# A change to a kernel

A Trainium2 kernel in Tile for eight cores. Each change is traced through the code before it is run; then its result is given, and at the end why.

## The inputs

From the reference program:

~~~python
D_MODEL = 1024
BATCH = 1
SEQ = 512
DEPTH = 1
CHUNK = 64
Q_BLOCK = 128
PLE_DIM = 256
EPS = 1e-6
NEG_INF = -1e30
MLA_HEADS = 8
MLA_Q_RANK = 256
MLA_KV_RANK = 128
MLA_NOPE = 64
MLA_ROPE = 32
MLA_QK = MLA_NOPE + MLA_ROPE
MLA_V = 64
ROPE_THETA = 10000.0
DIFF_HEADS = 4
DIFF_QK = 64
DIFF_V = 2 * DIFF_QK
MIX_WIDTH = MLA_HEADS * MLA_V + DIFF_HEADS * DIFF_V
NUM_BUCKETS = 32
MAX_DISTANCE = 1024
D_FF = 2816
CONV_WIDTH = 3
OFF_Q_LAT = 0
OFF_KV_LAT = OFF_Q_LAT + MLA_Q_RANK
OFF_K_ROPE = OFF_KV_LAT + MLA_KV_RANK
OFF_DIFF_Q = OFF_K_ROPE + MLA_ROPE
OFF_DIFF_K = OFF_DIFF_Q + DIFF_HEADS * 2 * DIFF_QK
OFF_DIFF_V = OFF_DIFF_K + DIFF_HEADS * 2 * DIFF_QK
IN_COLS = OFF_DIFF_V + DIFF_HEADS * DIFF_V
kernel_name = 'hybrid_mla_diffattn_convffn_ple'
~~~

The reference program's inputs, by name, type and shape, before any split over the cores:

~~~text
x: bfloat16 [1, 512, 1024]
p: bfloat16 [1, 1, 512, 256]
attn_norm_g: bfloat16 [1, 1024]
w_in: bfloat16 [1, 1024, 1952]
q_lat_norm_g: bfloat16 [1, 256]
w_uq: bfloat16 [1, 256, 768]
kv_lat_norm_g: bfloat16 [1, 128]
w_ukv: bfloat16 [1, 128, 1024]
mla_q_norm_g: bfloat16 [1, 96]
mla_k_norm_g: bfloat16 [1, 96]
diff_q_norm_g: bfloat16 [1, 64]
diff_k_norm_g: bfloat16 [1, 64]
lambda_q1: bfloat16 [1, 64]
lambda_k1: bfloat16 [1, 64]
lambda_q2: bfloat16 [1, 64]
lambda_k2: bfloat16 [1, 64]
diff_out_norm_g: bfloat16 [1, 128]
rel_bias: bfloat16 [32, 4]
w_out: bfloat16 [1, 1024, 1024]
ffn_norm_g: bfloat16 [1, 1024]
w_gate: bfloat16 [1, 1024, 2816]
w_up: bfloat16 [1, 1024, 2816]
conv_w: bfloat16 [1, 3, 2816]
conv_b: bfloat16 [1, 2816]
w_down: bfloat16 [1, 2816, 1024]
ple_norm_g: bfloat16 [1, 1024]
w_ple_gate: bfloat16 [1, 1024, 1024]
w_ple_proj: bfloat16 [1, 256, 1024]
~~~

## The kernel

This version passes the check below. Parts that the changes do not touch are left out, as marked.

~~~python
import math
import numpy as np
import concourse.bass as bass
from concourse import mybir
from concourse.libnrt import PhysicalAddress
from concourse.replica_groups import get_dma_mask_from_physical, logical_to_physical_core_id
G8 = [list(range(8))]
BF = mybir.dt.bfloat16
F32 = mybir.dt.float32
F16 = mybir.dt.float16
A = mybir.ActivationFunctionType
O = mybir.AluOpType
X = mybir.AxisListType.X
AX = ("core_a", "core_b", "hbm")
PAIR = ("core_a", "core_b")
EPS = 1e-6
SY = mybir.DependencyInfo(mybir.DependencyClass.Sync, mybir.DependencyReason.DATA)
NS = mybir.DependencyInfo(mybir.DependencyClass.NoSync, mybir.DependencyReason.DATA)
NEG = -1e30
LAM_INIT = 0.2
BW = 736
XS = 1.0 / 16
def input_shard_spec():
    return {
        "p": (None, None, AX, None),
        "w_uq": (None, None, PAIR),
        "w_ukv": (None, None, PAIR),
        "rel_bias": (None, PAIR),
        "w_gate": (None, None, AX),
        "w_up": (None, None, AX),
        "conv_w": (None, None, AX),
        "conv_b": (None, AX),
        "w_down": (None, AX, None),
    }
def _bucket(rel):
    nb, me = 16, 8
    n = np.abs(rel)
    nf = np.maximum(n, 1).astype(np.float32)
    large = me + (np.log(nf / np.float32(me)) / np.float32(math.log(1024 / me)) * np.float32(nb - me)).astype(np.int32)
    large = np.minimum(large, nb - 1)
    return (rel > 0).astype(np.int32) * nb + np.where(n < me, n, large)
def _consts():
    ident = np.eye(128, dtype=np.float32)
# ... lines 44 to 51 left out
    def cs(pos):
        ang = pos.astype(np.float32)[..., None] * inv
        c, s = np.cos(ang), np.sin(ang)
        return np.concatenate([c, c, -s, s], axis=-1).astype(np.float32)
    kt = cs(np.arange(512).reshape(4, 128).T).reshape(128, 256)
    qt = []
# ... lines 58 to 65 left out
    bf = np.concatenate([anti, blk, mask], axis=1)
    return ident, bf, pair, kt, np.stack(qt), oh
def kernel(tc, ins, outs):
    import contextlib
    import ml_dtypes
    nc = tc.nc
    v, s, g, pe, sp = nc.vector, nc.scalar, nc.gpsimd, nc.tensor, nc.sync
# ... lines 73 to 81 left out
    with contextlib.ExitStack() as st:
        W = st.enter_context(tc.sbuf_pool(name="w", bufs=1))
        R2 = st.enter_context(tc.sbuf_pool(name="rot", bufs=3))
        PS = st.enter_context(tc.psum_pool(name="ps", bufs=1))
        def nosync(a, b):
            tc.add_manual_dep(a.ins, b.ins.name, NS, reason="order")
        def T(name, shape, dt=BF, tag=None):
            return W.tile(shape, dt, name=name, tag=tag or name)
        def bank(name, slot, dt=F32):
            return PS.tile([128, 512 if dt == F32 else 1024], dt, name=name, tag="bank%d" % slot)
        def warm(n, slot, after=None, N=512):
            w = bank("warm", slot)
            with tc.high_priority(offset=-3000):
                for _ in range(n):
                    m_ = pe.matmul(w[:, 0:N], lhsT=wz[:, 0:128], rhs=wz[:, 0:N], start=True, stop=True)
                    if after is not None:
                        nosync(m_, after)
        x2d = ins["x"][0]
        w_in = ins["w_in"][0].rearrange("(k p) c -> p k c", p=128)
        identt = T("ident", [128, 128])
        sp.dma_start(out=identt[:], in_=c_id[:])
        ident = identt[:]
        x_sb = [T("x_sb%d" % t, [128, 1024], tag="A%d" % t) for t in range(4)]
        for t in range(2):
            sp.dma_start(out=x_sb[t][:], in_=x2d[128 * t:128 * t + 128, :])
        vp1 = T("vp1", [8, 128])
        s.dma_start(out=vp1[:], in_=ins["attn_norm_g"][0].rearrange("(k p) -> k p", p=128))
        pid = sp.partition_id()
        par = sp.snap(pid & 1)
        hj = sp.snap((pid >> 1) & 3)
        for t in range(2, 4):
            sp.dma_start(out=x_sb[t][:], in_=x2d[128 * t:128 * t + 128, :])
        def rows(name, n):
            return ins[name][0].rearrange("(k p) -> k p", p=128) if n > 1 else ins[name][0].unsqueeze(0)
        vp2 = T("vp2", [6, 128])
        g.dma_start(out=vp2[0:2, :], in_=rows("q_lat_norm_g", 2))
# ... lines 118 to 123 left out
        ohs = T("ohs", [32, BW])
        sp.dma_start(out=ohs[:], in_=c_oh[bass.ds(par, 1)].rearrange("a b c -> (a b) c"))
        w_lat = [T("w_lat%d" % h, [128, 4, 416]) for h in range(2)]
        wv = T("wv", [128, 8, 128])
# ... lines 128 to 133 left out
        sp.dma_start(out=w_ukv[:], in_=ins["w_ukv"][0])
        sp.dma_start(out=w_uq[:], in_=ins["w_uq"][0].rearrange("(k p) c -> p k c", p=128))
        ktab = T("ktab", [128, 256], F32)
        sp.dma_start(out=ktab[:], in_=c_kt[:])
        qtab = T("qtab", [128, 128], F32)
        sp.dma_start(out=qtab[:], in_=c_qt[bass.ds(par, 1)].rearrange("a p c -> (a p) c"))
        sp.dma_start(out=wk[:], in_=w_in[:, :, bass.ds(hj * 128 + 928, 128)])
        gq = T("gq", [128, 96])
        gk = T("gk", [128, 96])
        g.dma_start(out=gk[:], in_=ins["mla_k_norm_g"][0].partition_broadcast(128))
        g.dma_start(out=gq[:], in_=ins["mla_q_norm_g"][0].partition_broadcast(128))
        wz = T("wz", [128, 512])
        v.memset(wz[:], 0.0)
        epsb = T("epsb", [128, 1], F32)
        v.memset(epsb[:], EPS)
        epsx = T("epsx", [128, 1], F32)
        v.memset(epsx[:], EPS * XS * XS)
        scb = T("scb", [128, 2], F32)
        v.memset(scb[:, 0:1], -0.5 * math.log(96.0))
        v.memset(scb[:, 1:2], -0.5 * math.log(64.0))
        ones = T("ones", [128, 2])
        v.memset(ones[:, 0:1], 1.0)
        v.memset(ones[:, 1:2], 0.5)
        onef = T("onef", [1, 1], F32)
        v.memset(onef[:], 1.0)
        fin = [[T("fin%d%d" % (H, c), [128, 1024]) for c in range(2)] for H in range(2)]
        for f_ in fin[0] + fin[1]:
            v.memset(f_[:], 0.0)
        qdz = [T("qdz%d" % m, [128, 256]) for m in range(2)]
        for q_ in qdz:
            g.memset(q_[:], 0.0)
        gpar = g.partition_id()
        parg = g.snap(gpar & 1)
        mhalf = T("mhalf", [128, 1], F32)
        g.memset(mhalf[:], -0.5)
        gqr = T("gqr", [1, 96], F32)
        g.memset(gqr[:], 1.0)
        ssx = T("ssx", [128, 4], F32)
        ax = T("ax", [128, 4], F32)
        xT = [T("xT%d" % u, [128, 8, 256], F16) for u in range(2)]
        xq = [T("xq%d" % u, [128, 8, 128], F16) for u in range(2)]
        ET = mybir.EngineType
        region = tc.manual_schedule(engines={ET.PE, ET.DVE, ET.Activation, ET.Pool})
        region.__enter__()
        junk = [T("junk%d" % e, [128, 1024]) for e in range(2)]
        xd, xa = [None] * 4, [None] * 4
        ND = 5
        def sumsq(t):
            s.activation(junk[0][:], x_sb[t][:], A.Square, accum_out=ssx[:, t:t + 1])
        def sumsq_d(t):
            v.scalar_tensor_tensor(junk[1][:], x_sb[t][:], 1.0, x_sb[t][:], O.mult, O.mult, accum_out=ssx[:, t:t + 1])
        def tr(t):
            xd[t] = bank("xd", t, BF)
            xa[t] = bank("xa", 4 + t % 2, BF)
            for k in range(8):
                o, c = (xd[t], k) if k < ND else (xa[t], k - ND)
                pe.transpose(o[:, 128 * c:128 * c + 128], x_sb[t][:, 128 * k:128 * k + 128], ident)
        def dummy(n, N=512):
            for _ in range(n):
                pe.matmul(wbank[:, 0:N], lhsT=wz[:, 0:128], rhs=wz[:, 0:N], start=True, stop=True)
        def evac_d(t):
            v.tensor_tensor(xT[t // 2][:, 0:ND, 128 * (t % 2):128 * (t % 2) + 128], xd[t][:, 0:128 * ND].rearrange("p (k r) -> p k r", r=128), vc1[:, 0:ND].unsqueeze(2).to_broadcast([128, ND, 128]), O.mult)
        def evac_a(t):
            for k in range(ND, 8):
                s.activation(xT[t // 2][:, k, 128 * (t % 2):128 * (t % 2) + 128], xa[t][:, 128 * (k - ND):128 * (k - ND) + 128], A.Copy, scale=vc1[:, k:k + 1])
        def halves(a, n):
            return a.rearrange("p k (c i) -> p k c i", i=n)
        def pick(u):
            for t in range(2):
                g.tensor_copy(
                    halves(xq[u][:, :, 64 * t:64 * t + 64], 32),
                    halves(xT[u][:, :, 128 * t:128 * t + 128], 64)[:, :, :, bass.ds(parg * 32, 32)],
                )
        selb = T("selb", [128, 64])
        g.tensor_copy(selb[:].rearrange("p (c i) -> p c i", i=32), ident.rearrange("p (c i) -> p c i", i=64)[:, :, bass.ds(parg * 32, 32)])
        self_ = T("self", [128, 64], F32)
        g.tensor_copy(self_[:], selb[:])
        identf = T("identf", [128, 128], F32)
        g.tensor_copy(identf[:], ident)
        wbank = bank("warm", 7)
        dummy(5)
        vp1p = bank("vc1p", 6, BF)
        pe.transpose(vp1p[:, 0:8], vp1[:], ident[0:8, 0:8])
        vc1 = T("vc1", [128, 8], F32)
        v.tensor_scalar(vc1[:], vp1p[:, 0:8], XS, None, O.mult)
        id16t = T("id16", [128, 128], F16)
        id16 = id16t[:]
        dummy(1)
        tr(0)
        sumsq(0)
        evac_d(0)
        dummy(1)
        tr(1)
        evac_a(0)
        evac_d(1)
        dummy(1)
        tr(2)
        evac_a(1)
        evac_d(2)
        pick(0)
        dummy(1, 256)
        tr(3)
        evac_a(2)
        evac_d(3)
        evac_a(3)
        pick(1)
        brow = T("brow", [1, BW])
        for h in range(2):
            bps = bank("bps", (0, 7)[h])
            pe.matmul(bps[0:1, 0:BW // 2], lhsT=rb[:], rhs=ohs[:, h * BW // 2:(h + 1) * BW // 2], start=True, stop=True)
            s.activation(brow[:, h * BW // 2:(h + 1) * BW // 2], bps[0:1, 0:BW // 2], A.Copy)
        v.tensor_copy(id16t[:], ident)
        sumsq_d(2)
        sumsq(1)
        sumsq_d(3)
        lnx = T("lnx", [128, 4], F32)
        se128 = T("se128", [128, 4], F32)
        g.tensor_scalar(se128[:], ssx[:], 128 * EPS * XS * XS / 1024, 128 * EPS * EPS * XS * XS, O.mult, O.add)
        se64 = T("se64", [128, 4])
        g.tensor_scalar(se64[:], ssx[:], 64 * EPS * XS * XS / 1024, 64 * EPS * EPS * XS * XS, O.mult, O.add)
        bd = nc.dram_tensor("bias_scratch", [1, BW], BF)
        sp.dma_start(out=bd[:, :], in_=brow[:])
        sp.dma_start(out=wq[:], in_=w_in[:, :, bass.ds(hj * 128 + 416, 128)])
        sp.dma_start(out=wv[:], in_=w_in[:, :, bass.ds(hj * 128 + 1440, 128)])
        cb = T("cb", [128, 512])
        sp.dma_start(out=cb[:], in_=c_bf[:])
        anti, blk, maskr = cb[:, 0:128], cb[:, 128:256], cb[:, 256:512]
        bias = T("bias", [128, 768])
        for u in range(2):
            K = 256 + 256 * u
            for c in range(4):
                sp.dma_start(out=bias[32 * c:32 * c + 32, 256 * u:256 * u + K], in_=bass.AP(bd, 256 * (1 - u) + 64 * c, [[1, 32], [1, K]]))
        vp3 = T("vp3", [16, 128])
        sp.dma_start(out=vp3[0:8, :], in_=rows("ffn_norm_g", 8))
        sp.dma_start(out=vp3[8:16, :], in_=rows("ple_norm_g", 8))
        cw = T("cw", [4, 352])
        sp.dma_start(out=cw[0:3, :], in_=ins["conv_w"][0])
        sp.dma_start(out=cw[3:4, :], in_=ins["conv_b"][0:1, :])
        lv = T("lv", [128, 4, 64])
        for i, nm_ in enumerate(("lambda_q1", "lambda_k1", "lambda_q2", "lambda_k2")):
            sp.dma_start(out=lv[:, i, :], in_=ins[nm_][0].partition_broadcast(128))
        w_g = T("w_g", [128, 8, 352])
        w_u = T("w_u", [128, 8, 352])
        for wt, nm_ in ((w_g, "w_gate"), (w_u, "w_up")):
            for h in range(2):
                sp.dma_start(out=wt[:, 4 * h:4 * h + 4, :], in_=ins[nm_][0].rearrange("(k p) c -> p k c", p=128)[:, 4 * h:4 * h + 4, :])
        p_sb = T("p_sb", [64, 256])
        sp.dma_start(out=p_sb[:], in_=ins["p"][0, 0])
        w_out = [T("w_out%d" % h, [128, 4, 1024]) for h in range(2)]
        wo = ins["w_out"][0].rearrange("(k p) c -> p k c", p=128)
        for kt in range(8):
            sp.dma_start(out=w_out[kt // 4][:, kt % 4, :], in_=wo[:, kt, :])
        xr = T("xr", [128, 512])
        pairM = T("pairM", [128, 128], F32)
        kAB = T("kAB", [128, 4, 2, 32], F32)
        qAB = T("qAB", [128, 2, 2, 32], F32)
        def rope_table(tab, src, gg, n):
            sv = src[:].rearrange("p (t a h i) -> p t a h i", a=2, h=2, i=16)
            g.tensor_tensor(tab[:, :, 0, :], src[:].rearrange("p (t a i) -> p t a i", a=2, i=32)[:, :, 0, :], gg[:, 64:96].unsqueeze(1).to_broadcast([128, n, 32]), O.mult)
            for h in range(2):
                g.tensor_tensor(tab[:, :, 1, 16 * h:16 * h + 16], sv[:, :, 1, h, :], gg[:, 80 - 16 * h:96 - 16 * h].unsqueeze(1).to_broadcast([128, n, 16]), O.mult)
        g.tensor_tensor(gqr[:, 0:64], gq[0:1, 0:64], gk[0:1, 0:64], O.mult)
        rope_table(kAB, ktab, gk, 4)
        zk = [bank("zk%d" % u, 1 + u) for u in range(2)]
        for h in range(2):
            if h == 1:
                vc2p = bank("vc2p", 6, BF)
                pe.transpose(vc2p[:, 0:6], vp2[:], ident[0:6, 0:6])
            for u in range(2):
                for k in range(4):
                    pe.matmul(zk[u][:, 0:256], lhsT=w_lat[h][:, k, 256:384], rhs=xT[u][:, 4 * h + k, :], start=(h == 0 and k == 0), stop=(h == 1 and k == 3))
        vc2 = T("vc2", [128, 6], F32)
        v.tensor_copy(vc2[:], vc2p[:, 0:6])
        rps = bank("rps", 3)
        for t in range(4):
            for k in range(8):
                pe.matmul(rps[:, 32 * t:32 * t + 32], lhsT=xT[t // 2][:, k, 128 * (t % 2):128 * (t % 2) + 128], rhs=w_lat[k // 4][:, k % 4, 384:416], start=(k == 0), stop=(k == 7))
        zq = bank("zq", 5)
        def zq_mm(u):
            for i in range(2):
                for k in range(8):
                    pe.matmul(zq[:, 256 * i + 128 * u:256 * i + 128 * u + 128], lhsT=w_lat[k // 4][:, k % 4, 128 * i:128 * i + 128], rhs=xq[u][:, k, :], start=(k == 0), stop=(k == 7))
        gdqk = T("gdqk", [128, 1], F32)
        g.tensor_tensor(gdqk[:], vc2[:, 4:5], vc2[:, 5:6], O.mult)
        god = T("god", [128, 1], F32)
        g.tensor_scalar(god[:], vc2[:, 3:4], 1.0 - LAM_INIT, 1.0, O.mult, O.mult)
        zkT = T("zkT", [128, 512], F16)
        sqk = T("sqk", [128, 512])
        for u in range(2):
            v.tensor_scalar(zkT[:, 256 * u:256 * u + 256], zk[u][:, 0:256], vc2[:, 2:3], None, O.mult)
            s.activation(sqk[:, 256 - 256 * u:512 - 256 * u], zk[1 - u][:, 0:256], A.Square)
        s.activation(lnx[:], ssx[:], A.Ln, bias=epsx[:], scale=XS * XS / 1024)
        s.activation(ax[:], lnx[:], A.Exp, scale=-0.5)
        zq_mm(0)
        mps = [bank("mps0", 4), bank("mps1", 6)]
        mkv = [d[:].rearrange("p (t m c) -> p t m c", m=2, c=128) for d in mps]
        for t in range(4):
            pe.matmul(mps[t // 2][:, 256 * (t % 2):256 * (t % 2) + 256], lhsT=zkT[:, 128 * t:128 * t + 128], rhs=w_ukv[:], start=True, stop=True)
        ssp = bank("ssp", 0)
        pe.matmul(ssp[:, 0:4], lhsT=identf[:], rhs=se128[:], start=True, stop=False)
        for t in range(4):
            pe.matmul(ssp[:, t:t + 1], lhsT=sqk[:, 128 * t:128 * t + 128], rhs=ones[:, 0:1], start=False, stop=(t == 3))
        gqp = bank("gqp", 7)
        pe.matmul(gqp[0:96, 0:1], lhsT=gqr[:], rhs=onef[:], start=True, stop=True)
        msq = T("msq", [128, 8, 64], F32)
        for h in range(2):
            s.activation(msq[:, 4 * h:4 * h + 4, :], mkv[h][:, :, :, 0:64].rearrange("p t m c -> p (t m) c"), A.Square)
        krs = T("krs", [128, 4, 32], F32)
        v.tensor_tensor(krs[:], rps[:, 0:128].rearrange("p (t c) -> p t c", c=32), ax[:].unsqueeze(2).to_broadcast([128, 4, 32]), O.mult)
        krq = T("krq", [128, 4, 32], F32)
        krA = T("krA", [128, 4, 32], F32)
        krB = T("krB", [128, 4, 32], F32)
        g.tensor_tensor(krA[:], krs[:], kAB[:, :, 0, :], O.mult)
        for h in range(2):
            g.tensor_tensor(krB[:, :, 16 * h:16 * h + 16], krs[:, :, 16 - 16 * h:32 - 16 * h], kAB[:, :, 1, 16 * h:16 * h + 16], O.mult)
        g.tensor_tensor(krA[:], krA[:], krB[:], O.add)
        rope_table(qAB, qtab, gq, 2)
        lnl = T("lnl", [128, 6], F32)
        sl_ = T("sl", [128, 6], F32)
        sl2 = T("sl2", [128, 6], F32)
        s.activation(lnl[:, 0:4], ssp[:, 0:4], A.Ln, scale=1.0 / 128)
        s.activation(sl2[:, 0:4], lnl[:, 0:4], A.Exp, scale=-1.0)
        s.activation(sl_[:, 0:4], lnl[:, 0:4], A.Exp, scale=-0.5)
        zq_mm(1)
        mss = T("mss", [128, 12], F32)
        mssv = mss[:].rearrange("p (t m) -> p t m", m=2)
        mln = T("mln", [128, 12], F32)
        mrs = T("mrs", [128, 12], F32)
        mrv = mrs[:].rearrange("p (t m) -> p t m", m=2)
        mrl = T("mrl", [128, 6, 2], F32)
        mrlf = mrl[:].rearrange("p t m -> p (t m)")
        krss = T("krss", [128, 4], F32)
        gqk = T("gqk", [96, 1], F32)
        v.tensor_tensor(krq[:], krs[:], krs[:], O.mult)
        v.tensor_reduce(krss[:], krq[:], X, O.add)
        v.tensor_copy(gqk[:], gqp[0:96, 0:1])
        v.tensor_reduce(mss[:, 0:8], msq[:], X, O.add)
        v.tensor_tensor(mssv[:, 0:4], mssv[:, 0:4], sl2[:, 0:4].unsqueeze(2).to_broadcast([128, 4, 2]), O.mult)
        v.tensor_tensor(mssv[:, 0:4], mssv[:, 0:4], krss[:].unsqueeze(2).to_broadcast([128, 4, 2]), O.add)
        s.activation(mln[:, 0:8], mss[:, 0:8], A.Ln, bias=epsb[:], scale=1.0 / 96)
        s.activation(mrs[:, 0:8], mln[:, 0:8], A.Exp, scale=-0.5)
        zqT = T("zqT", [128, 512], F16)
        for i in range(2):
            v.tensor_scalar(zqT[:, 256 * i:256 * i + 256], zq[:, 256 * i:256 * i + 256], vc2[:, i:i + 1], None, O.mult)
        qd = bank("qd", 2)
        for u in range(2):
            for k in range(8):
                pe.matmul(qd[:, 128 * u:128 * u + 128], lhsT=wq[:, k, :], rhs=xq[u][:, k, :], start=(k == 0), stop=(k == 7))
        mq = bank("mq", 7)
        for u in range(2):
            for i in range(2):
                pe.matmul(mq[:, 192 * u:192 * u + 192], lhsT=zqT[:, 256 * i + 128 * u:256 * i + 128 * u + 128], rhs=w_uq[:, i, :], start=(i == 0), stop=(i == 1))
        kd = bank("kd", 1)
        def kd_mm(u):
            for k in range(8):
                pe.matmul(kd[:, 256 * u:256 * u + 256], lhsT=wk[:, k, :], rhs=xT[u][:, k, :], start=(k == 0), stop=(k == 7))
        kd_mm(0)
        qraw = mq[:, 0:384].rearrange("p (t d) -> p t d", d=96)
        qmn = T("qmn", [128, 4, 96], F16)
        qrr = T("qrr", [128, 2, 2, 32], F32)
        qA = T("qA", [128, 2, 2, 32], F32)
        qB = T("qB", [128, 2, 2, 32], F32)
        mqsq = T("mqsq", [128, 384], F32)
        kmn = T("kmn", [128, 4, 2, 96], F16)
        vm = T("vm", [128, 4, 2, 64])
        dsq = T("dsq", [128, 256])
        s.activation(dsq[:], qd[:, 0:256], A.Square)
        sqq = T("sqq", [128, 512])
        s.activation(sqq[:], zq[:], A.Square)
        v.tensor_tensor(mrl[:, 0:4], mrv[:, 0:4], sl_[:, 0:4].unsqueeze(2).to_broadcast([128, 4, 2]), O.mult)
        g.tensor_tensor(kmn[:, :, :, 64:96], krA[:].unsqueeze(2).to_broadcast([128, 4, 2, 32]), mrv[:, 0:4].unsqueeze(3).to_broadcast([128, 4, 2, 32]), O.mult)
        for h in range(2):
            v.tensor_tensor(kmn[:, 2 * h:2 * h + 2, :, 0:64], mkv[h][:, :, :, 0:64], mrl[:, 2 * h:2 * h + 2, :].unsqueeze(3).to_broadcast([128, 2, 2, 64]), O.mult)
        v.tensor_copy(qrr[:].rearrange("p u m d -> p (u m) d"), qraw[:, :, 64:96])
        for h in range(2):
            v.tensor_tensor(vm[:, 2 * h:2 * h + 2], mkv[h][:, :, :, 64:128], sl_[:, 2 * h:2 * h + 2].unsqueeze(2).unsqueeze(3).to_broadcast([128, 2, 2, 64]), O.mult)
        s.activation(qmn[:, :, 0:64], qraw[:, :, 0:64], A.Copy)
        s.activation(mqsq[:], mq[:, 0:384], A.Square)
        g.tensor_tensor(qA[:], qrr[:], qAB[:, :, 0, :].unsqueeze(2).to_broadcast([128, 2, 2, 32]), O.mult)
        for h in range(2):
            g.tensor_tensor(qB[:, :, :, 16 * h:16 * h + 16], qrr[:, :, :, 16 - 16 * h:32 - 16 * h], qAB[:, :, 1, 16 * h:16 * h + 16].unsqueeze(2).to_broadcast([128, 2, 2, 16]), O.mult)
        g.tensor_tensor(qmn[:, :, 64:96], qA[:].rearrange("p u m d -> p (u m) d"), qB[:].rearrange("p u m d -> p (u m) d"), O.add)
        ssq = bank("ssq", 3)
        for t in range(2):
            pe.matmul(ssq[64 * t:64 * t + 64, 0:2], lhsT=self_[:], rhs=se128[:].rearrange("p (u t) -> p t u", t=2)[:, t], start=True, stop=False)
        for u in range(2):
            for i in range(2):
                pe.matmul(ssq[:, u:u + 1], lhsT=sqq[:, 256 * i + 128 * u:256 * i + 128 * u + 128], rhs=ones[:, 1:2], start=False, stop=(u == 1 and i == 1))
        dqp = bank("dqp", 0)
        pe.matmul(dqp[:, 0:256], lhsT=blk, rhs=dsq[:], start=True, stop=False)
        for u in range(2):
            for t in range(2):
                c = 128 * u + 64 * t
                pe.matmul(dqp[:, c:c + 64], lhsT=se64[:, 2 * u + t:2 * u + t + 1].to_broadcast([128, 128]), rhs=selb[:], start=False, stop=(u == 1 and t == 1))
        kmT = T("kmT", [96, 2, 512], F16)
        ktp = bank("ktp", 7, F16)
        for t in range(4):
            for m in range(2):
                pe.transpose(ktp[0:96, 512 * m + 128 * t:512 * m + 128 * t + 128], kmn[:, t, m, :], id16)
        dsk = T("dsk", [128, 512])
        dkp = bank("dkp", 3)
        def dk_sq(u):
            s.activation(dsk[:, 256 * u:256 * u + 256], kd[:, 256 * u:256 * u + 256], A.Square)
        def dk_mm(u):
            pe.matmul(dkp[:, 256 * u:256 * u + 256], lhsT=blk, rhs=dsk[:, 256 * u:256 * u + 256], start=True, stop=False)
            for t in range(2 * u, 2 * u + 2):
                pe.matmul(dkp[:, 128 * t:128 * t + 128], lhsT=se64[:, t:t + 1].to_broadcast([128, 128]), rhs=ident, start=False, stop=(t == 2 * u + 1))
# ... lines 441 to 446 left out
        def dk_r(u):
            c = slice(256 * u, 256 * u + 256)
            s.activation(rdk[:, c], dkp[:, c], A.Ln, scale=1.0 / 64)
            s.activation(rdk[:, c], rdk[:, c], A.Exp, scale=-0.5)
        def dk_T(u):
            c = slice(256 * u, 256 * u + 256)
            v.tensor_tensor(kdT[:, c], kd[:, c], rdk[:, c], O.mult)
# ... lines 454 to 476 left out
        SB, PB, TP, TB = [None] * 7, [None] * 7, [None] * 7, [None] * 7
        def stS(i):
            f, u, ms = steps[i]
            K = 256 + 256 * u
            sps = SB[i] = bank("sps", (5, 0, 3, 7, 2, 5, 1)[i])
            for e, m in enumerate(ms):
                o = sps[:, K * e:K * e + K]
                if f == 0:
                    pe.matmul(o, lhsT=qdz[m][:, 128 * u:128 * u + 128], rhs=kdT[:, 0:K], start=True, stop=False)
                    pe.matmul(o, lhsT=anti, rhs=bias[:, 256 * u:256 * u + K], start=False, stop=True)
                else:
                    pe.matmul(o, lhsT=qmT[:, 2 * u + m, :], rhs=kmT[:, m, 0:K], start=True, stop=False)
                    pe.matmul(o[:, K - 256:K], lhsT=anti, rhs=maskr, start=False, stop=True)
# ... lines 490 to 503 left out
        def late_vecs():
            pe.transpose(vc3p[:, 0:16], vp3[:], ident[0:16, 0:16])
            for m in range(3):
                M = 96 if m == 2 else 128
                pe.transpose(vc3p[0:M, 16 + 4 * m:20 + 4 * m], cw[:, 128 * m:128 * m + M], ident[0:4, 0:4])
            s.activation(vc3[:], vc3p[:, 0:16], A.Copy)
            s.activation(cwc[:, 0:8], vc3p[:, 16:24], A.Copy)
            s.activation(cwc[0:96, 8:12], vc3p[0:96, 24:28], A.Copy)
# ... lines 512 to 514 left out
        def col(f, u, m):
            return 4 * f + 2 * u + m
        def stM(i, split=False):
            f, u, ms = steps[i]
            K = 256 + 256 * u
# ... lines 520 to 523 left out
            def unit():
                v.tensor_tensor(nm[:, c:c + n], nm[:, c:c + n], mrlf[:, q:q + n], O.mult)
            if split:
                return unit
            if f == 1:
                unit()
        def stE(i):
            f, u, ms = steps[i]
            K = 256 + 256 * u
            P = PB[i] = R2.tile([128, 512], F16, name="P", tag="P", bufs=7)
            for e, m in enumerate(ms):
                c = col(f, u, m)
                s.activation(P[:, K * e:K * e + K], SB[i][:, K * e:K * e + K], A.Exp, bias=nm[:, c:c + 1], scale=(mrlf[:, 8 + 2 * u + m:9 + 2 * u + m] if f == 1 else 1.0), accum_out=sm[:, c:c + 1])
        def width(i):
            f, u, ms = steps[i]
            return (256 + 256 * u) * len(ms)
        nt = [0]
        def fill(n=1):
            for _ in range(n):
                pe.matmul(oM[:, 256:512], lhsT=wz[:, 0:128], rhs=wz[:, 0:256], start=True, stop=True)
        def stT(i):
            TP[i] = bank("tp", (7, 0, 3, 1, 5)[nt[0]], BF if steps[i][0] == 0 else F16)
            nt[0] += 1
            for b in range(width(i) // 128):
                pe.transpose(TP[i][:, 128 * b:128 * b + 128], PB[i][:, 128 * b:128 * b + 128], ident if steps[i][0] == 0 else id16)
        def stC(i, eng=0):
            TB[i] = R2.tile([128, 512], BF if steps[i][0] == 0 else F16, name="PT", tag="PT", bufs=4)
            w = width(i)
            if eng == 0:
                v.tensor_copy(TB[i][:, 0:w], TP[i][:, 0:w])
            else:
                s.activation(TB[i][:, 0:w], TP[i][:, 0:w], A.Copy)
        rcn = T("rcn", [128, 2], F32)
        odn = T("odn", [128, 2, 128])
        ods = T("ods", [128, 128], F32)
        oss = T("oss", [128, 2], F32)
        esm = T("esm", [128, 2], F32)
        def rcp(u):
            v.reciprocal(rc[:, 2 * u:2 * u + 2], sm[:, 2 * u:2 * u + 2])
        def rcm(u):
            v.scalar_tensor_tensor(rcn[:, u:u + 1], rc[:, 2 * u + 1:2 * u + 2], nlam[:], sm[:, 2 * u:2 * u + 1], O.mult, O.mult)
        def rce(u):
            v.scalar_tensor_tensor(esm[:, u:u + 1], sm[:, 2 * u:2 * u + 1], EPS, sm[:, 2 * u:2 * u + 1], O.mult, O.mult)
        def rms(u):
            s.activation(ods[:], oD[u][:, 0:128], A.Square, accum_out=oss[:, u:u + 1])
            s.activation(oss[:, u:u + 1], oss[:, u:u + 1], A.Ln, bias=esm[:, u:u + 1], scale=1.0 / 128)
            s.activation(oss[:, u:u + 1], oss[:, u:u + 1], A.Exp, scale=-0.5)
        def stX(i):
            u = steps[i][1]
            w = width(i)
            Pc = R2.tile([128, 512], BF, name="Pc", tag="Pc", bufs=2)
            v.scalar_tensor_tensor(Pc[:, 0:w], PB[i][:, 0:w], rcn[:, u:u + 1], PB[i - 1][:, 0:w], O.mult, O.add)
            PB[i] = Pc
        def stO(i):
            f, u, ms = steps[i]
            nb = 2 + 2 * u
            if f == 0:
                for b in range(nb):
                    pe.matmul(oD[u][:, 0:128], lhsT=TB[i][:, 128 * b:128 * b + 128], rhs=vd[:, b, :], start=(b == 0), stop=(b == nb - 1))
                return
            for e, m in enumerate(ms):
                for b in range(nb):
                    lh = TB[i][:, 128 * (nb * e + b):128 * (nb * e + b) + 128]
                    pe.matmul(oM[:, 128 * u + 64 * m:128 * u + 64 * m + 64], lhsT=lh, rhs=vm[:, b, m, :], start=(b == 0), stop=(b == nb - 1))
        vps = bank("vps", 6)
        def v_mm(t):
            for k in range(8):
                pe.matmul(vps[:, 128 * t:128 * t + 128], lhsT=xT[t // 2][:, k, 128 * (t % 2):128 * (t % 2) + 128], rhs=wv[:, k, :], start=(k == 0), stop=(k == 7))
        stM(0)
        stS(3)
        dk_T(1)
        ls = T("ls", [128, 2], F32)
        nlam = T("nlam", [128, 1], F32)
        late_vecs()
        for wt in (w_g, w_u):
            for k in range(8):
                g.tensor_scalar(wt[:, k, :], wt[:, k, :], vc3[:, k:k + 1], 1.0, O.mult, O.mult)
        v_mm(0)
        stE(0)
        stM(3)
        stE(3)
        stS(4)
        stM(4)
        stE(4)
        v.tensor_reduce(ls[:], lp[:], X, O.add)
        s.activation(ls[:], ls[:], A.Exp)
        stS(1)
        stS(2)
        oM = bank("oM", 4)
        def vd_c(t):
            s.activation(vd[:, t, :], vps[:, 128 * t:128 * t + 128], A.Copy, scale=ax[:, t:t + 1])
        stM(1)
        v.tensor_tensor(nlam[:], ls[:, 1:2], ls[:, 0:1], O.subtract)
        v.tensor_scalar(nlam[:], nlam[:], -LAM_INIT, None, O.add)
        stE(1)
        stM(2)
        stS(5)
        stE(2)
        v_mm(1)
        stS(6)
        M5 = stM(5, True)
        M5()
        stT(0)
        v_mm(2)
        v_mm(3)
        rcp(1)
        stE(5)
        M6 = stM(6, True)
        rcp(0)
        M6()
        stE(6)
        rcm(1)
        rcm(0)
        oD = [bank("oD0", 2), bank("oD1", 6)]
        stT(5)
        stX(2)
        stX(4)
        fill(3)
        stT(2)
        stC(5)
        stT(6)
        stT(4)
        fill(2)
        for t in range(4):
            vd_c(t)
        stC(2, 1)
        stC(0)
        stC(4)
        stC(6)
        rce(0)
        rce(1)
        v.reciprocal(rc[:, 4:8], sm[:, 4:8])
        stO(5)
        stO(0)
        stO(4)
        rms(0)
        stO(6)
        stO(2)
        rms(1)
        yds = T("yds", [128, 256])
        yms = T("yms", [128, 256])
        omn = T("omn", [128, 256])
        otp = bank("otp", 3, BF)
        omp = bank("omp", 7, BF)
        def od_n(u):
            if u == 0:
                v.tensor_scalar(odn[:, u, :], oD[u][:, 0:128], oss[:, u:u + 1], None, O.mult)
            else:
                s.activation(odn[:, u, :], oD[u][:, 0:128], A.Copy, scale=oss[:, u:u + 1])
            pe.transpose(otp[:, 128 * u:128 * u + 128], odn[:, u, :], ident)
        v.tensor_tensor(omn[:].rearrange("p (c d) -> p c d", d=64), oM[:, 0:256].rearrange("p (c d) -> p c d", d=64), rc[:, 4:8].unsqueeze(2).to_broadcast([128, 4, 64]), O.mult)
        for u in range(2):
            pe.transpose(omp[:, 128 * u:128 * u + 128], omn[:, 128 * u:128 * u + 128], ident)
        pps = bank("pps", 0, BF)
        for k in range(2):
            pe.transpose(pps[:, 64 * k:64 * k + 64], p_sb[:, 128 * k:128 * k + 128], ident[0:64, 0:64])
        od_n(0)
        wbank = bank("warm", 1)
        dummy(1)
        ymc = v.tensor_copy(yms[:], omp[:, 0:256])
        late = [sp.dma_start(out=xr[32 * q:32 * q + 32, :].rearrange("p (h c) -> p h c", h=2), in_=x2d[bass.ds(pid * 64, 64), 256 * q:256 * q + 256].rearrange("(p h) c -> p h c", h=2)) for q in range(4)]
        late.append(sp.dma_start(out=pairM[:], in_=c_pair[:]))
        for d_ in late[0:1]:
            tc.add_manual_dep(d_.ins, ymc.ins.name, SY, reason="after the first half of the exchange")
        od_n(1)
        dummy(1)
        v.tensor_scalar(yds[:], otp[:, 0:256], god[:], None, O.mult)
        dummy(1, 128)
        pT = T("pT", [128, 2, 64])
        s.activation(pT[:].rearrange("p k r -> p (k r)"), pps[:, 0:128], A.Copy, scale=0.5)
        region.__exit__(None, None, None)
        y2 = T("y2", [128, 2, 8, 32])
        yd, ym = y2[:, 0], y2[:, 1]
        with tc.collective(replica_groups=G8, shared_outs=[y2[:]], sems=2) as cc:
            inc = [cc.remote_dma_broadcast_einops(dst, src[:].rearrange("p (q i) -> p q i", i=32), remote_sem=cc.sems[c], rearrange="R p S f -> S p R f") for c, (dst, src) in enumerate(((ym, yms), (yd, yds)))]
            for c in range(2):
                cc.wait_inc(cc.sems[c], inc[c], acquire=[(ym, yd)[c]])
        region = tc.manual_schedule(engines={ET.PE, ET.DVE, ET.Activation})
        region.__enter__()
        FP = ((0,), (2,), (1, 3))
        x1p = [bank("x1p%d" % c, (2, 7, 6)[c]) for c in range(3)]
        def x1_mm(part, c, js):
            for e, b in enumerate(FP[c]):
                H, k = divmod(b, 2)
                for j in js:
                    for q in range(4):
                        m_ = pe.matmul(
                            x1p[c][32 * q:32 * q + 32, 128 * e:128 * e + 128], lhsT=(ym, yd)[part].rearrange("p r c -> p (r c)")[:, 64 * j:64 * j + 64].rearrange("p (i h) -> p h i", h=2)[:, H],
                            rhs=w_out[part][:, j, 256 * q + 128 * k:256 * q + 128 * k + 128],
                            start=(part == 0 and j == 0 and e == 0), stop=(part == 1 and j == 3 and e == len(FP[c]) - 1),
                        )
            return m_
        w_pp = T("w_pp", [128, 2, 1024])
        for c in range(3):
            m_ = x1_mm(0, c, range(4))
            if c == 0:
                d_ = sp.dma_start(out=w_pp[:], in_=ins["w_ple_proj"][0].rearrange("(k p) c -> p k c", p=128))
                tc.add_manual_dep(d_.ins, m_.ins.name, SY, reason="after the exchange")
        x1b = [T("x1b%d" % c, [128, 128 * len(bs)]) for c, bs in enumerate(FP)]
        h1T = [T("h1T%d" % c, [128, len(bs), 128]) for c, bs in enumerate(FP)]
        h1p = [bank("h1p%d" % c, (4, 5, 3)[c], BF) for c in range(3)]
        ss1 = T("ss1", [128, 4], F32)
        sqj = T("sqj", [128, 512], BF)
        def blocks(a, c):
            if c < 2:
                return a[:, 128 * FP[c][0]:128 * FP[c][0] + 128]
            return a.rearrange("p (h k f) -> p k h f", h=2, k=2)[:, 1]
        def piece(a, c):
            return a[:, 0:128] if c < 2 else a[:, 0:256].rearrange("p (h f) -> p h f", h=2)
        def x1_b(c):
            v.tensor_tensor(piece(x1b[c][:], c), piece(x1p[c][:], c), blocks(xr[:], c), O.add)
        def x1_t(c):
            n = len(FP[c])
            for e in range(n):
                pe.transpose(h1p[c][:, 128 * e:128 * e + 128], x1b[c][:, 128 * e:128 * e + 128], ident)
            if c < 2:
                s.activation(h1T[c][:].rearrange("p k r -> p (k r)"), h1p[c][:, 0:128 * n], A.Copy)
            else:
                v.tensor_copy(h1T[c][:].rearrange("p k r -> p (k r)"), h1p[c][:, 0:128 * n])
        x1_mm(1, 0, range(4))
        x1_b(0)
        x1_mm(1, 1, range(4))
        x1_b(1)
        x1_mm(1, 2, range(2))
        x1_t(0)
        x1_mm(1, 2, range(2, 4))
        x1_b(2)
        x1_t(1)
        x1_t(2)
        for c, bs in enumerate(FP):
            for e, b in enumerate(bs):
                s.activation(sqj[:, 128 * b:128 * b + 128], x1b[c][:, 128 * e:128 * e + 128], A.Square, accum_out=ss1[:, b:b + 1])
        ss1t = T("ss1t", [128, 2], F32)
        v.tensor_reduce(ss1t[:], ss1[:].rearrange("p (h k) -> p h k", k=2), X, O.add)
        ppj = bank("ppj", 1)
        for H in range(2):
            for k in range(2):
                for q in range(4):
                    pe.matmul(ppj[32 * q:32 * q + 32, 256 * H:256 * H + 256], lhsT=pT[:].rearrange("p k (i h) -> p k h i", h=2)[:, k, H], rhs=w_pp[:, k, 256 * q:256 * q + 256], start=(k == 0), stop=(k == 1))
        pss = bank("pss", 0)
        for H in range(2):
            pe.matmul(pss[:, 0:64].rearrange("p (i h) -> p h i", h=2)[:, H], lhsT=ss1t[:, H:H + 1].to_broadcast([128, 128]), rhs=pairM[:, 0:32], start=True, stop=True)
        pj = T("pj", [128, 512], F32)
        x1 = T("x1", [128, 512], F32)
        for c in range(3):
            v.tensor_tensor(blocks(x1[:], c), piece(x1p[c][:], c), blocks(xr[:], c), O.add)
        r1s = T("r1s", [128, 64], F32)
        s.activation(r1s[:], pss[:, 0:64], A.Ln, bias=epsb[:], scale=1.0 / 1024)
        s.activation(r1s[:], r1s[:], A.Exp, scale=-0.5)
        s.activation(pj[:], ppj[:], A.Copy)
        s.preload_act_table_set("silu_and_others")
        hT = [T("hT%d" % c, [128, 8, len(bs), 4, 32]) for c, bs in enumerate(FP)]
        r1b = T("r1b", [128, 8, 64], F32)
        with tc.collective(replica_groups=G8, shared_outs=[h[:] for h in hT] + [r1b[:]], sems=4) as cc:
            inc = [
                cc.remote_dma_broadcast_einops(hT[c][:].rearrange("p r k q i -> p r (k q i)"), h1T[c][:].rearrange("p k r -> p (k r)"), remote_sem=cc.sems[c], repeat="R p f -> S p R f")
                for c in range(3)
            ]
            inc.append(cc.remote_dma_broadcast_einops(r1b[:], r1s[:], remote_sem=cc.sems[3], repeat="R p f -> S p R f"))
            for c in range(4):
                cc.wait_inc(cc.sems[c], inc[c], acquire=[(hT + [r1b])[c][:]])
        r1bc = r1b[:].rearrange("p r i -> p (r i)")
        Ms = [128, 128, 96]
        kb = [(c, q) for c in range(3) for q in range(4)]
        def ffn_mm(ps, w, m, c, q):
            o = ps[0:Ms[m], :].rearrange("p (r i h) -> p h r i", r=8, h=2)
            if c < 2:
                o, x_ = o[:, c], hT[c][:, :, 0, q, :]
            else:
                o, x_ = ps[0:Ms[m], :].rearrange("p (r i h) -> p r h i", r=8, h=2), hT[c][:, :, :, q, :]
            return pe.matmul(o, lhsT=w[:, 2 * q + c // 2, 128 * m:128 * m + Ms[m]], rhs=x_, start=(c, q) == kb[0], stop=(c, q) == kb[-1])
        gps = [bank("gps%d" % m, (6, 7, 0)[m]) for m in range(3)]
        g0 = None
        for c in range(3):
            for m in range(3):
                for e in kb:
                    if e[0] == c:
                        gm = ffn_mm(gps[m], w_g, m, *e)
                        g0 = g0 or gm
        w_pg = T("w_pg", [128, 8, 1024])
        w_d = T("w_d", [128, 3, 1024])
        for m in range(3):
            d_ = sp.dma_start(out=w_d[0:Ms[m], m, :], in_=ins["w_down"][0, 128 * m:128 * m + Ms[m]])
            tc.add_manual_dep(d_.ins, g0.ins.name, SY, reason="after the broadcast")
        for h in range(4):
            d_ = sp.dma_start(out=w_pg[:, 2 * h:2 * h + 2, :], in_=ins["w_ple_gate"][0].rearrange("(k p) c -> p k c", p=128)[:, 2 * h:2 * h + 2, :])
            tc.add_manual_dep(d_.ins, g0.ins.name, SY, reason="after the broadcast")
        ups = [bank("ups%d" % m, 1 + m) for m in range(3)]
        for m in range(3):
            for e in kb:
                ffn_mm(ups[m], w_u, m, *e)
        act = [T("act%d" % m, [128, 512]) for m in range(3)]
        gn = [T("gn%d" % m, [128, 512], F32, tag="A%d" % m) for m in range(3)]
        cv = [R2.tile([128, 512], F32, name="cv", tag="cv", bufs=3) for m in range(3)]
        def f_gn(m):
            v.tensor_tensor(gn[m][0:Ms[m], :], gps[m][0:Ms[m], :], r1bc[0:Ms[m], :], O.mult)
        def f_id(m):
            s.activation(cv[m][0:Ms[m], :], gn[m][0:Ms[m], :], A.Identity, scale=cwc[0:Ms[m], 4 * m + 2:4 * m + 3], bias=cwc[0:Ms[m], 4 * m + 3:4 * m + 4])
        def f_tap(m):
            for j in (1, 2):
                v.scalar_tensor_tensor(cv[m][0:Ms[m], j:512], gn[m][0:Ms[m], 0:512 - j], cwc[0:Ms[m], 4 * m + 2 - j:4 * m + 3 - j], cv[m][0:Ms[m], j:512], O.mult, O.add)
        def f_silu(m):
            s.activation(cv[m][0:Ms[m], :], cv[m][0:Ms[m], :], A.Silu)
        def f_r1(e, m):
            e.tensor_tensor(cv[m][0:Ms[m], :], cv[m][0:Ms[m], :], r1bc[0:Ms[m], :], O.mult)
        def f_act(m):
            v.tensor_tensor(act[m][0:Ms[m], :], cv[m][0:Ms[m], :], ups[m][0:Ms[m], :], O.mult)
        f_gn(0)
# ... lines 832 to 848 left out
        NP = 4
        ds = [T("ds%d" % c, [128, 8, 128]) for c in range(NP)]
        dr = [T("dr%d" % c, [128, 8, 128]) for c in range(NP)]
        dps = []
        def down_mm(dp, b, q0, ms, n=2):
            H, k = divmod(b, 2)
            for m in ms:
                for q in range(n):
                    c0 = 256 * (q0 + q) + 128 * k
                    pe.matmul(
                        dp[:, 256 * q:256 * q + 256].rearrange("p (s i) -> p s i", i=32), lhsT=w_d[0:Ms[m], m, c0:c0 + 128],
                        rhs=act[m][0:Ms[m], :].rearrange("p (s i h) -> p h s i", s=8, h=2)[:, H], start=(m == 0 and q == 0), stop=(m == 2 and q == n - 1),
                    )
        def down(cc, b):
            tiles = []
            for q0 in (0, 2, 3) if b == 3 else (0, 2):
                dp = bank("dp", (4, 5, 6, 4, 5, 6, 4, 5, 3)[len(dps)])
                dps.append(dp)
# ... lines 867 to 870 left out
            for dp, q0 in tiles:
                n = 1 if b == 3 and q0 > 0 else 2
                down_mm(dp, b, q0, (2,) if b == 0 else (0, 1, 2), n)
                o = ds[b][:].rearrange("p s (q i) -> p q s i", i=32)[:, q0:q0 + n]
                a = dp[:, 0:256 * n].rearrange("p (q s i) -> p q s i", q=n, i=32)
                if b == 0 and q0 == 0:
                    v.tensor_copy(o, a)
                else:
                    s.activation(o, a, A.Copy)
            inc = cc.remote_dma_broadcast_einops(dr[b][:], ds[b][:], remote_sem=cc.sems[b], rearrange="R p S f -> S p R f")
            cc.wait_inc(cc.sems[b], inc, acquire=[dr[b][:]])
        x2 = T("x2", [128, 512], F32, tag="rdk")
# ... lines 883 to 889 left out
        def ple_sum_t(b):
            v.tensor_reduce(sT[b][:], dr[b][:].rearrange("p r f -> p f r"), X, O.add)
            g.tensor_copy(sb[b][:], sT[b][:])
            v.tensor_tensor(sx[b][:], sT[b][:], h1T[2 * b][:, 0, :], O.add)
            v.tensor_tensor(h2T[:, b], sx[b][:].rearrange("p (q i) -> p q i", i=32), plg[:, b].unsqueeze(2).to_broadcast([128, 4, 32]), O.mult)
        def ple_rows(b):
            cs = slice(128 * b, 128 * b + 128)
            x2p = bank("x2p", 1 + b)
            for q in range(4):
                pe.matmul(x2p[32 * q:32 * q + 32, 0:128], lhsT=sb[b][:, 32 * q:32 * q + 32], rhs=ident, start=True, stop=True)
            v.tensor_tensor(x2[:, cs], x2p[:, 0:128], x1[:, cs], O.add)
            s.activation(sqj[:, cs], x2[:, cs], A.Square, scale=1.0 / 16, accum_out=ss2[:, b:b + 1])
        def ple_sum(b):
            cs = slice(128 * b, 128 * b + 128)
            x2p = bank("x2p", (1, 2, 6, 4)[b])
            for r in range(8):
                for q in range(4):
                    pe.matmul(x2p[32 * q:32 * q + 32, 0:128], lhsT=dr[b][:, r, 32 * q:32 * q + 32], rhs=ident, start=(r == 0), stop=(r == 7))
            a = x2p[:, 0:128]
            v.tensor_tensor(x2b[b][:], a, x1[:, cs], O.add)
            s.activation(sqj[:, cs], x2b[b][:], A.Square, scale=1.0 / 16, accum_out=ss2[:, b:b + 1])
            return a
        def ple_t(b):
            o = h2p[:, 128 * b:128 * b + 128]
            pe.transpose(o, x2b[b][:], ident)
            v.tensor_tensor(h2T[:, b], o.rearrange("p (q i) -> p q i", i=32), plg[:, b % 2].unsqueeze(2).to_broadcast([128, 4, 32]), O.mult)
        def ple_g(b, ks=range(4)):
            H, k = divmod(b, 2)
            for q_ in ks:
                for q in range(4):
                    pe.matmul(gp[H][32 * q:32 * q + 32, 0:256], lhsT=h2T[:, b, q_, :], rhs=w_pg[:, 2 * q_ + k, 256 * q:256 * q + 256], start=(k == 0 and q_ == 0), stop=(k == 1 and q_ == 3))
        def ple_x2(b, a):
            cs = slice(128 * b, 128 * b + 128)
            v.tensor_tensor(x2[:, cs], a, x1[:, cs], O.add)
        def ple_r(H, ps2):
            pe.matmul(ps2, lhsT=pairM[:], rhs=ss2[:, 2 * H:2 * H + 2], start=True, stop=True)
            v.tensor_scalar(r2[:, H:H + 1], ps2[:, 0:1], ps2[:, 1:2], 4.0 * EPS, O.add, O.add)
            g.tensor_tensor(r2[:, H:H + 1], r2[:, H:H + 1], mhalf[:], O.pow)
        def ple_th(H):
            cs = slice(256 * H, 256 * H + 256)
            s.activation(gt[:, cs], gp[H][:, 0:256], A.Tanh, scale=r2[:, H:H + 1])
        def ple_s(H):
            cs = slice(256 * H, 256 * H + 256)
            v.scalar_tensor_tensor(gt[:, cs], gt[:, cs], 1.0, pj[:, cs], O.add, O.mult)
        def ple_o(H):
            cs = slice(256 * H, 256 * H + 256)
            v.tensor_tensor(ob[H][:], gt[:, cs], x2[:, cs], O.add)
        def gather(cc, H):
            for arm in tc.SwitchCoreId([ET.Pool], n=128):
# ... lines 939 to 944 left out
                moves = [
                    ([bass.Src(ob[H][32 * q:32 * q + 32, :])], [bass.Dst(fin[H][c][32 * r:32 * r + 32, 256 * q:256 * q + 256], rid=to.rid, pnc=to.pnc, write_sem=cc.sems[2 * H + c].sem)])
                    for q in range(4)
                ]
                cc.remote_dma_fused([bass.RemoteDMATransfer(dma_engine_mask=masks[me], pieces=moves)])
                if me == 0:
                    for c_ in range(2):
                        cc.wait_inc(cc.sems[2 * H + c_], sum(bin(m).count("1") for m in masks[4 * c_:4 * c_ + 4]), acquire=[fin[H][c_][:]])
        ov = outs[0][0].rearrange("(c p h) f -> h c p f", c=2, h=2)
        def store(H):
            for c in range(2):
                (sp if H == 0 or c == 0 else s).dma_start(out=ov[H, c], in_=fin[H][c][:])
        a2a = tc.collective(replica_groups=G8, shared_outs=[d[:] for d in dr], sems=NP)
        cc = a2a.__enter__()
# ... lines 959 to 1005 left out
~~~

## The check

Each version is built for the chip and then run in the instruction-level simulator with its race detector on. The run must end, and the outputs must be finite and agree with the reference within bounds. A version can fail by a data race, a semaphore race, a deadlock, NaN or inf, wrong values, a read of memory that it has not written, or a refusal by the build. The simulator fills memory that was never written with NaN and refuses most reads of bytes that still belong to an earlier tile. Tile gives a tile its slot at its first write; tiles of one tag take their slots in the order in which the code first writes them, while other ready work may be reordered; a deadlock over slots is found when the kernel is built.

## Change 1, to the kernel above

~~~diff
--- before.py
+++ after.py
@@ -681,9 +681,9 @@
         wbank = bank("warm", 1)
         dummy(1)
         ymc = v.tensor_copy(yms[:], omp[:, 0:256])
-        late = [sp.dma_start(out=xr[32 * q:32 * q + 32, :].rearrange("p (h c) -> p h c", h=2), in_=x2d[bass.ds(pid * 64, 64), 256 * q:256 * q + 256].rearrange("(p h) c -> p h c", h=2)) for q in range(4)]
+        late = [(sp if q % 2 == 0 else s).dma_start(out=xr[32 * q:32 * q + 32, :].rearrange("p (h c) -> p h c", h=2), in_=x2d[bass.ds(pid * 64, 64), 256 * q:256 * q + 256].rearrange("(p h) c -> p h c", h=2)) for q in range(4)]
         late.append(sp.dma_start(out=pairM[:], in_=c_pair[:]))
-        for d_ in late[0:1]:
+        for d_ in late:
             tc.add_manual_dep(d_.ins, ymc.ins.name, SY, reason="after the first half of the exchange")
         od_n(1)
         dummy(1)
~~~

### Trace

1. Hunk, first line: the four DMAs that fill `xr` no longer all come from `sp`. q=0 and q=2 stay on `sp`, while q=1 and q=3 are issued by `s`, the ScalarE queue. Destinations are `xr[32q:32q+32, :]`, and the source is `x2d[bass.ds(pid * 64, 64), 256q:256q+256]`. Second part: `late[0:1]` becomes `late`, so five DMAs (four `xr`, one `pairM`) get a Sync edge from `ymc`. No tag, bank or shape changes.

2. Do the four writes overlap? q=0 takes partitions 0-31, q=1 32-63, q=2 64-95, q=3 96-127. Each is viewed as (p=32, h=2, c=256), i.e. 512 columns, and the source has 64 rows as (32, 2, 256). The shapes match and the destinations are disjoint. The Trainium skill's page on DMA says that queues share the 16 engines and that nothing orders two DMAs except a completion semaphore. Disjoint bytes need no order between them.

3. Does the reader wait for both queues? The first reader is `x1_b(0)`, which adds `blocks(xr[:], 0)` over all 128 partitions, so it depends on all four writes. `xr = T("xr", [128, 512])` is one tile with one tag, and Tile generates the waits per writer. `pairM` is first read by the `pss` matmuls as `rhs=pairM[:, 0:32]`, and its DMA still comes from `sp`. No unordered access appears here.

4. Formerly only `late[0]` carried the edge, and the other four stood behind it on the one in-order `sp` queue. With the split, q=1 on `s` would not be held by q=0, so edges on all of `late` are what restores the delay. The edge is only for timing: `xr` has no earlier tenant, and `x2d` is an input.

5. Can the new waits form a cycle? `manual_schedule(engines={ET.PE, ET.DVE, ET.Activation, ET.Pool})` keeps ScalarE in code order. The two DMAs on `s` follow `rms(1)` and precede the `s.activation` of `od_n(1)`. They wait for `ymc`, a VectorE copy of `omp`. `omp` comes from PE transposes of `omn`, which needs `oM` and `rc`. All of those stand before `od_n(0)`; `od_n(0)` needs `oss` from `rms(0)`, earlier on ScalarE. Nothing that `ymc` needs is behind the new DMAs on ScalarE. ScalarE is delayed, and no cycle closes.

6. Is a plain DMA legal on `s`? The Trainium skill's page on DMA lists both SP and ACT as HWDGE issuers. There is no cast: `x2d` rows were loaded into BF tiles on `sp`, where a cast would also be barred, and `xr` is BF by the default of `T`. Descriptor counts stay tiny. The transfer itself is legal.

7. Which register holds the offset? The code sets `pid = sp.partition_id()`, so the value is fetched on the SyncE. Its uses are `sp.snap(pid & 1)`, `sp.snap((pid >> 1) & 3)` and DMAs on `sp`. Where Pool needs the same number, the kernel obtains it anew: `gpar = g.partition_id()` and `parg = g.snap(gpar & 1)`, and `pick` uses `parg`. No printed line has `s.partition_id()`. The Trainium skill's architecture page says that each engine has its own instruction stream and sequencer.

8. Does anything carry `pid` over to ScalarE? For q=1 the operand is `bass.ds(pid * 64, 64)` with `pid` belonging to `sp`, while the instruction belongs to ScalarE. `pid * 64` must be lowered to register operations of the issuing engine, and its leaf is a value obtained through another engine. q=3 has the same operand; q=0 and q=2 are fine. Values are kept per engine, so ScalarE has no printed definition of it. The Trainium skill does not say what the builder does with such an operand. Only if `partition_id()` gave an engine-free expression could it be lowered again on `s`; the separate fetch for Pool speaks against that.

9. Other uses of `s` as a DMA issuer: the `vp1` load has a static source, and `store` sends to static `ov[H, c]`. Neither shows a dynamic offset on this queue, so neither supports the new use.

10. Weighing: memory order, waits, shapes and queues close. The one open fault is the SyncE value used as an address on ScalarE, met while the instruction is built, before any run. A refusal by the build is the forecast; a silently accepted foreign register would instead read the wrong rows. If the value proves engine-free, the version passes, with the riskiest access being `xr` at q=1, closed by the tracked read in `x1_b`.

Verdict before the run: the build refuses it (chance of passing: 27 in 100).

### Result

The version was refused by the build.

~~~text
AssertionError: Invalid engine Activation for AP AP(tensor=DRamTensorHandle(name='x', shape=VecI64([1, 512, 1024]), dtype=dt.bfloat16, base_partition=0, manual_sbuf_range=None, manual_base_name=None, donated_from=None), offset=RuntimeValue(val=BinaryOp(left=RuntimeValue(val=BinaryOp(left=RuntimeValue(val=BinaryOp(left=RuntimeValue(val=RegisterHandle(name="SP_tmp_partition_id_114", engine=SP), min_val=0, max_val=7, guaranteed_mod_val=0, out_of_modulus=1), right=RuntimeValue(val=64, min_val=64, max_val=64, guaranteed_mod_val=0, out_of_modulus=64), op=mult), min_val=0, max_val=448, guaranteed_mod_val=0, out_of_modulus=64), right=RuntimeValue(val=1024, min_val=1024, max_val=1024, guaranteed_mod_val=0, out_of_modulus=1024), op=mult), min_val=0, max_val=458752, guaranteed_mod_val=0, out_of_modulus=1024), right=RuntimeValue(val=256, min_val=256, max_val=256, guaranteed_mod_val=0, out_of_modulus
~~~

## Trying a fix

Steps 7 and 8 found this fault. "Invalid engine Activation" names the issuer `s` of q=1 and q=3; `SP_tmp_partition_id_114`, `engine=SP`, is `pid`, multiplied by 64 and by the row of 1024. ScalarE needs its own `partition_id()` value.

~~~diff
--- before.py
+++ after.py
@@ -682,5 +682,6 @@
         dummy(1)
         ymc = v.tensor_copy(yms[:], omp[:, 0:256])
-        late = [(sp if q % 2 == 0 else s).dma_start(out=xr[32 * q:32 * q + 32, :].rearrange("p (h c) -> p h c", h=2), in_=x2d[bass.ds(pid * 64, 64), 256 * q:256 * q + 256].rearrange("(p h) c -> p h c", h=2)) for q in range(4)]
+        spid = s.partition_id()
+        late = [(sp if q % 2 == 0 else s).dma_start(out=xr[32 * q:32 * q + 32, :].rearrange("p (h c) -> p h c", h=2), in_=x2d[bass.ds((pid if q % 2 == 0 else spid) * 64, 64), 256 * q:256 * q + 256].rearrange("(p h) c -> p h c", h=2)) for q in range(4)]
         late.append(sp.dma_start(out=pairM[:], in_=c_pair[:]))
         for d_ in late:
~~~

Each DMA now takes its row offset from a register of its own issuer, as `gpar` already does for Pool, so the engine test should hold for all four. The new risk is the fetch itself: it stands inside the region that schedules Activation by hand, while the printed fetches for `sp` and `g` stand before it. The waits on `ymc` close no cycle, and the four writes to `xr` are disjoint, so a pass is likely. Chance of passing: 82 in 100.

The patched version passed the check.

The pass confirms that a ScalarE value from `spid = s.partition_id()` makes the odd loads legal, and that five edges from `ymc` and the fetch inside the region close no cycle; the patched version was not run on a chip. It cures the fault, keeps the split and all edges, and gives up only one more fetch and register. The fetch could probably also stand beside `gpar`, before the region, but no run tried that. No run tested the wider edges alone. The message breaks off at `out_of_modulus`, before the value of that modulus; the 256 that it prints last is the term `256 * q` of q=1, so it reports that load, and q=3 has the same fault by the code.

## Why change 1 failed

An access pattern whose offset rests on one engine's register is refused on an instruction of another engine. The rule comes from the build's message, and the kernel's separate fetch for Pool agrees with it. Before the change these lines were protected because all four loads of `xr` went out on `sp`, the engine that had fetched `pid`.

On a chip. The build refuses this version, so no program exists and nothing reaches a chip.

The trace in hindsight. The forecast was right. Step 7 decided it, by tracing `pid` to `sp.partition_id()` and setting it against Pool's separate `g.partition_id()`; step 8 named q=1 as the first bad operand.

Step 4 goes further than the code shows when it says that the other four loads stood behind `late[0]`: `manual_schedule` does not list SyncE, so Tile may place ready loads ahead of the one that waits. The verdict does not rest on this.

Step 8 left open whether the value might be engine-free, and said so; the refusal settles that it is not.

Steps 2, 3, 5 and 6, on disjoint partitions, tracked readers, a missing cycle and legal queues, were not run for the refused version. The patched version keeps the split and the five edges, and its pass agrees with those steps.

To carry over. When a DMA is moved to another issuing engine, trace each runtime offset in its access patterns to the engine whose `partition_id()` or `snap` produced it; here a SyncE value on ScalarE was refused.
